# A change to a kernel

A Trainium2 kernel in Tile. Each change is traced through the code before it is run; then its result is given, and at the end why.

## The reference

~~~python
import jax, jax.numpy as jnp
from jax import lax
import numpy as np
D_MODEL = 1024
BATCH = 1
SEQ = 1024
DEPTH = 1
D_MIX = D_MODEL
SB_HEAD_DIM = 64
SB_WIDTH = D_MIX // 2
SB_HEADS = SB_WIDTH // SB_HEAD_DIM
GDN_HEAD_DIM = 128
GDN_WIDTH = D_MIX - SB_WIDTH
GDN_HEADS = GDN_WIDTH // GDN_HEAD_DIM
CONV_WIDTH = 4
CHUNK = 64
BLOCK_Q = 128
EPS = 1e-6
IN_SPLITS = (SB_WIDTH, SB_WIDTH, SB_WIDTH, SB_WIDTH,
             GDN_WIDTH, GDN_WIDTH, GDN_WIDTH, GDN_WIDTH,
             GDN_HEADS, GDN_HEADS)
D_IN = sum(IN_SPLITS)
kernel_name = "hybrid_stickbreak_gated_deltanet_block"
def rmsnorm(x, w):
    x32 = x.astype(jnp.float32)
    y = x32 * lax.rsqrt(jnp.mean(x32 * x32, axis=-1, keepdims=True) + EPS)
    return (y * w.astype(jnp.float32)).astype(x.dtype)
def l2norm(x):
    x32 = x.astype(jnp.float32)
    return x32 * lax.rsqrt(jnp.sum(x32 * x32, axis=-1, keepdims=True) + EPS)
def causal_depthwise_conv(x, w):
    k_taps, t_len = w.shape[0], x.shape[1]
    xp = jnp.pad(x, ((0, 0), (k_taps - 1, 0), (0, 0)))
    out = xp[:, 0:t_len] * w[0]
    for i in range(1, k_taps):
        out = out + xp[:, i:i + t_len] * w[i]
    return out
def stick_breaking_attention(q, k, v):
    t_len, d = q.shape[2], q.shape[3]
    scale = float(1.0 / np.sqrt(d))
    outs = []
    for blk in range(t_len // BLOCK_Q):
        start, end = blk * BLOCK_Q, (blk + 1) * BLOCK_Q
        qb = q[:, :, start:end]
        kb, vb = k[:, :, :end], v[:, :, :end]
        z = jnp.einsum('bhqd,bhkd->bhqk', qb, kb).astype(jnp.float32) * scale
        t_idx = start + jnp.arange(BLOCK_Q)
        s_idx = jnp.arange(end)
        causal = s_idx[None, :] < t_idx[:, None]
        sp = jnp.where(causal, jax.nn.softplus(z), 0.0)
        tail = lax.cumsum(sp, axis=sp.ndim - 1, reverse=True) - sp
        attn = jnp.where(causal, jnp.exp(jax.nn.log_sigmoid(z) - tail), 0.0)
        outs.append(jnp.einsum('bhqk,bhkd->bhqd', attn.astype(v.dtype), vb))
    return jnp.concatenate(outs, axis=2)
def gated_delta_chunked(q, k, v, g, beta):
    out_dtype = v.dtype
    b, h, t_len, dk = q.shape
    dv = v.shape[-1]
    n_chunks = t_len // CHUNK
    q = q.astype(jnp.float32) * float(dk ** -0.5)
    k = k.astype(jnp.float32)
    v = v.astype(jnp.float32)
    resh = lambda a: a.reshape((b, h, n_chunks, CHUNK) + a.shape[3:])
    q, k, v, g, beta = resh(q), resh(k), resh(v), resh(g.astype(jnp.float32)), resh(beta.astype(jnp.float32))
    g = lax.cumsum(g, axis=g.ndim - 1)
    incl = jnp.tril(jnp.ones((CHUNK, CHUNK), dtype=bool))
    strict = jnp.tril(jnp.ones((CHUNK, CHUNK), dtype=bool), k=-1)
    decay = jnp.exp(jnp.where(incl, g[..., :, None] - g[..., None, :], -jnp.inf))
    k_beta = k * beta[..., None]
    v_beta = v * beta[..., None]
    a_mat = jnp.where(strict, jnp.einsum('bhnid,bhnjd->bhnij', k_beta, k) * decay, 0.0)
    eye = jnp.eye(CHUNK, dtype=jnp.float32)
    rhs = jnp.concatenate([v_beta, k_beta * jnp.exp(g)[..., None]], axis=-1)
    sol = lax.linalg.triangular_solve(a_mat + eye, rhs, left_side=True, lower=True,
                                      unit_diagonal=True)
    u, w = sol[..., :dv], sol[..., dv:]
    attn_intra = jnp.where(incl, jnp.einsum('bhnid,bhnjd->bhnij', q, k) * decay, 0.0)
    def step(state, inp):
        q_c, k_c, u_c, w_c, g_c, a_c = inp
        v_new = u_c - jnp.einsum('bhcd,bhde->bhce', w_c, state)
        o_c = jnp.einsum('bhcd,bhde->bhce', q_c * jnp.exp(g_c)[..., None], state) \
            + jnp.einsum('bhij,bhje->bhie', a_c, v_new)
        g_last = g_c[..., -1]
        state = state * jnp.exp(g_last)[..., None, None] + jnp.einsum(
            'bhcd,bhce->bhde', k_c * jnp.exp(g_last[..., None] - g_c)[..., None], v_new)
        return state, o_c
    mv = lambda a: jnp.moveaxis(a, 2, 0)
    state0 = jnp.zeros((b, h, dk, dv), dtype=jnp.float32)
    _, o = lax.scan(step, state0, (mv(q), mv(k), mv(u), mv(w), mv(g), mv(attn_intra)))
    o = jnp.moveaxis(o, 0, 2).reshape(b, h, t_len, dv)
    return o.astype(out_dtype)
def setup_inputs(seed: int = 0) -> dict:
    key = jax.random.key(seed)
    ks = jax.random.split(key, 10)
    f32 = jnp.float32
    x = jax.random.normal(ks[0], (BATCH, SEQ, D_MODEL), f32)
    norm1_w = 1.0 + 0.02 * jax.random.normal(ks[1], (DEPTH, D_MODEL), f32)
    w_in = jax.random.normal(ks[2], (DEPTH, D_MODEL, D_IN), f32) * D_MODEL ** -0.5
    sb_norm_w = 1.0 + 0.02 * jax.random.normal(ks[3], (DEPTH, SB_HEAD_DIM), f32)
    gdn_conv_w = jax.random.normal(ks[4], (DEPTH, CONV_WIDTH, 3 * GDN_WIDTH), f32) * CONV_WIDTH ** -0.5
    gdn_A_log = jnp.log(jax.random.uniform(ks[5], (DEPTH, GDN_HEADS), f32, 1.0, 16.0))
    dt = jnp.exp(jax.random.uniform(ks[6], (DEPTH, GDN_HEADS), f32, float(np.log(1e-3)), float(np.log(1e-1))))
    gdn_dt_bias = dt + jnp.log(-jnp.expm1(-dt))
    gdn_norm_w = 1.0 + 0.02 * jax.random.normal(ks[7], (DEPTH, GDN_HEAD_DIM), f32)
    w_out = jax.random.normal(ks[8], (DEPTH, D_MIX, D_MODEL), f32) * D_MIX ** -0.5
    final_norm_w = 1.0 + 0.02 * jax.random.normal(ks[9], (D_MODEL,), f32)
    return {"x": x, "norm1_w": norm1_w, "w_in": w_in, "sb_norm_w": sb_norm_w,
            "gdn_conv_w": gdn_conv_w, "gdn_A_log": gdn_A_log, "gdn_dt_bias": gdn_dt_bias,
            "gdn_norm_w": gdn_norm_w, "w_out": w_out, "final_norm_w": final_norm_w}
def reference(x, norm1_w, w_in, sb_norm_w, gdn_conv_w, gdn_A_log, gdn_dt_bias,
              gdn_norm_w, w_out, final_norm_w):
    b, t_len, _ = x.shape
    split_idx = [int(s) for s in np.cumsum(IN_SPLITS)[:-1]]
    to_heads = lambda a, n, d: a.reshape(b, t_len, n, d).transpose(0, 2, 1, 3)
    for layer in range(DEPTH):
        h = rmsnorm(x, norm1_w[layer])
        proj = jnp.einsum('btd,de->bte', h, w_in[layer])
        sb_q, sb_k, sb_v, sb_z, g_q, g_k, g_v, g_z, g_b, g_a = jnp.split(proj, split_idx, axis=-1)
        o_sb = stick_breaking_attention(to_heads(sb_q, SB_HEADS, SB_HEAD_DIM),
                                        to_heads(sb_k, SB_HEADS, SB_HEAD_DIM),
                                        to_heads(sb_v, SB_HEADS, SB_HEAD_DIM))
        o_sb = rmsnorm(o_sb.transpose(0, 2, 1, 3), sb_norm_w[layer]).reshape(b, t_len, SB_WIDTH)
        o_sb = o_sb * jax.nn.silu(sb_z)
        qkv = jax.nn.silu(causal_depthwise_conv(jnp.concatenate([g_q, g_k, g_v], axis=-1),
                                                gdn_conv_w[layer]))
        gq, gk, gv = jnp.split(qkv, 3, axis=-1)
        gq = l2norm(to_heads(gq, GDN_HEADS, GDN_HEAD_DIM)).astype(x.dtype)
        gk = l2norm(to_heads(gk, GDN_HEADS, GDN_HEAD_DIM)).astype(x.dtype)
        gv = to_heads(gv, GDN_HEADS, GDN_HEAD_DIM)
        beta = jax.nn.sigmoid(g_b.astype(jnp.float32)).transpose(0, 2, 1)
        decay = (-jnp.exp(gdn_A_log[layer].astype(jnp.float32))
                 * jax.nn.softplus(g_a.astype(jnp.float32) + gdn_dt_bias[layer].astype(jnp.float32)))
        decay = decay.transpose(0, 2, 1)
        o_gdn = gated_delta_chunked(gq, gk, gv, decay, beta)
        o_gdn = rmsnorm(o_gdn.transpose(0, 2, 1, 3), gdn_norm_w[layer]).reshape(b, t_len, GDN_WIDTH)
        o_gdn = o_gdn * jax.nn.silu(g_z)
        mixed = jnp.concatenate([o_sb, o_gdn], axis=-1)
        x = x + jnp.einsum('bte,ed->btd', mixed, w_out[layer])
    return rmsnorm(x, final_norm_w)
_drawn_inputs = setup_inputs
def setup_inputs(seed=0):
    import zlib
    import numpy as np
    out = dict(_drawn_inputs(seed))
    spreads = {}
    factors = {'norm1_w': 3.154, 'sb_norm_w': 6.45, 'gdn_norm_w': 7.69, 'final_norm_w': 2.846}
    for name, (base, spread) in spreads.items():
        noise = np.random.default_rng([zlib.crc32(name.encode()), seed]).standard_normal(out[name].shape)
        drawn = base * np.exp(spread * noise) if base else spread * noise
        out[name] = __import__('jax').numpy.asarray(drawn.astype(out[name].dtype))
    for name, factor in factors.items():
        out[name] = (out[name] * factor).astype(out[name].dtype)
    return out
~~~

## The kernel

This version passes the check below. Parts that the changes do not touch are left out, as marked.

~~~python
import heapq
from contextlib import ExitStack
import numpy as np
import concourse.bass as bass
import concourse.tile as tile
from concourse import mybir
from concourse.masks import make_identity
F32 = mybir.dt.float32
F32R = mybir.dt.float32r
I32 = mybir.dt.int32
AF = mybir.ActivationFunctionType
ALU = mybir.AluOpType
AX = mybir.AxisListType
P = 128
T = 1024
D = 1024
NB = T // P
NK = D // P
SBH = 8
# ... lines 20 to 26 stand in the diff
HOPS = {"A": 145, "G": 75, "P": 197, "V": 130, "S": 900}
TO_PE = 70
PORT = 60
def _rsqrt(V, pool, y, a, n, tag):
    u = pool.tile([P, n], F32, tag=tag, name=tag) if pool else tag
    V.tensor_scalar(y.bitcast(I32), a.bitcast(I32), -0.5, float(0x5F3759DF), ALU.mult, ALU.add)
    for _ in range(3):
        V.scalar_tensor_tensor(u, y, -0.5, y, ALU.mult, ALU.mult)
        V.tensor_tensor(u, u, a, ALU.mult)
        r = V.scalar_tensor_tensor(y, u, 1.5, y, ALU.add, ALU.mult)
    return r
def _rsqrt1(V, y, a, h, u):
    V.tensor_scalar(y.bitcast(I32), a.bitcast(I32), -0.5, float(0x5F3759DF), ALU.mult, ALU.add)
    V.tensor_scalar(h, a, -0.5, None, ALU.mult)
    for _ in range(3):
        V.scalar_tensor_tensor(u, y, h, y, ALU.mult, ALU.mult)
        V.scalar_tensor_tensor(y, u, 1.5, y, ALU.add, ALU.mult)
class Op:
    def __init__(self, eng, ins, cost, prio, seq, table):
        self.eng, self.ins, self.cost, self.prio, self.seq, self.table = eng, ins, cost, prio, seq, table
        self.waits, self.ready, self.end, self.users, self.followers, self.begun = 0, 0.0, None, [], [], False
        self.port = False
class Region:
    def __init__(self, shape, space, before):
        self.free = int(np.prod(shape[1:]))
        self.space = space
        n = 1 if space == bass.MemoryType.PSUM else 4 * self.free if space == "SB" else -(-self.free * shape[0] // 16)
        self.writer = np.full(n, -1, np.int64)
        self.mark = np.zeros(n, bool)
        self.reads, self.ops, self.before, self.prev, self.held = [], [], before, None, False
    def ids(self, ap):
# ... lines 58 to 61 left out
        if self.space == "SB":
            p0 = off // self.free
            first = np.arange(p0 // 32, (p0 + ap.ap[0][1] - 1) // 32 + 1) * self.free + off % self.free
            dims = [(s, n) for s, n in ap.ap[1:] if s]
        else:
            first = np.array([off])
            if dims and dims[-1][0] == 1 and dims[-1][1] % 16 == 0:
                dims[-1] = (16, dims[-1][1] // 16)
        for s, n in dims:
            first = np.add.outer(first, s * np.arange(n)).ravel()
# ... lines 72 to 74 left out
class Pool:
    def __init__(self, ck, pool, space="SB", before=()):
        self.ck, self.pool, self.space, self.before = ck, pool, space, list(before)
        self.slots, self.all, self.last = {}, [], {}
    def tile(self, shape, dtype, name, tag=None, bufs=1, turn=False):
        if tag is None:
            t = self.pool.tile(shape, dtype, name=name)
        else:
            t = self.pool.tile(shape, dtype, tag=tag, bufs=bufs, name=name)
        key = tag or name
        slots = self.slots.setdefault(key, [])
        before = list(self.before)
        if len(slots) == bufs:
            old = slots[0] if turn else next((r for r in slots if r.idle(self.ck.now)), slots[0])
            slots.remove(old)
            before += old.ops
        r = Region(shape, self.space, before)
        r.prev = self.last.get(key)
        self.last[key] = r
        slots.append(r)
        self.all.append(r)
        self.ck.regions[t.tensor.name] = r
        return t
    def room(self, tag, bufs):
        slots = self.slots.get(tag, ())
        return len(slots) < bufs or any(r.idle(self.ck.now) for r in slots)
    def ops(self):
        return [o for r in self.all for o in r.ops]
class Model:
    def __init__(self, engines):
        self.now, self.events, self.seq = 0.0, [], 0
        self.regions = {}
        self.heads = {e: [] for e in "VAGS"}
        self.busy = {e: False for e in "VAGS"}
        self.order = {e: [] for e in "VAGS"}
        self.pe, self.pe_busy, self.pe_began, self.table, self.dma = [], False, 0.0, None, 0.0
        self.prio, self.pe_rows = 0, 128
        self.held = {"V": 0.0, "G": 0.0}
        for e, real in engines.items():
            setattr(self, e, Recorder(self, e, real))
    def at(self, t, f, *args):
        self.seq += 1
        heapq.heappush(self.events, (t, self.seq, f, args))
    def hold(self, held, *tiles):
        for t in tiles:
            self.regions[t.tensor.name].held = held
    def advance(self):
        t, _, f, args = heapq.heappop(self.events)
# ... lines 123 to 206 left out
    def start(self, eng):
# ... lines 208 to 219 left out
        if op.port:
            wait = max(0.0, self.held["G" if eng == "V" else "V"] - self.now)
# ... lines 222 to 232 left out
    def pull(self):
        if self.pe and not self.pe_busy and not self.pe[0].waits:
# ... lines 235 to 237 left out
            at = max(self.now, op.ready, self.pe_began + op.load)
# ... lines 239 to 250 left out
class Recorder:
    def __init__(self, model, eng, real):
        self.model, self.eng, self.real = model, eng, real
# ... lines 254 to 270 left out
    if eng == "V" and name in ("tensor_scalar", "tensor_copy") and outs[0].space != bass.MemoryType.PSUM and outs[0].shape[-1] % 2 == 0:
# ... lines 272 to 308 left out
class Stream:
    def __init__(self, gen, prio, other):
        self.gen, self.prio, self.other = gen, prio, other
        self.waits, self.gate = [], None
    def ready(self, ck):
        if self.gate and not self.gate():
            return False
        return all(o.end is not None and o.end + HOPS[o.eng] + TO_PE <= ck.now for o in self.waits)
# ... lines 317 to 329 left out
        ck.prio = s.other
# ... lines 331 to 343 left out
def block(tc, xT_d, x_d, n1_d, wE_d, wC_d, conv_d, alog_d, dtb_d, mixw_d, wo_d, fnw_d, out_d):
    nc = tc.nc
    ck = Model({"V": nc.vector, "A": nc.scalar, "G": nc.gpsimd, "P": nc.tensor, "S": nc.sync})
    V, A, G, TE, S = ck.V, ck.A, ck.G, ck.P, ck.S
    with ExitStack() as top:
# ... lines 349 to 355 left out
        ps = open_pool("ps", bass.MemoryType.PSUM)
        def pst(tag, bufs):
            return ps.tile([P, 512], F32, tag=tag, bufs=bufs, name=tag)
        pp = lambda: pst("pp", 2)
        pc = lambda: pst("pc", 1)
        pz = lambda: pst("pz", 4)
        po = lambda: pst("po", 1)
        step = cst.tile([P, 512], F32, name="step")
# ... lines 364 to 392 left out
        pr = open_pool("pr", side="right")
# ... lines 394 to 397 left out
        s0 = open_pool("s0", ctx=s0_ctx)
        s1 = open_pool("s1", ctx=s1_ctx, side="right")
        class Columns:
            def __init__(self, e):
                self.e, self.raw, self.hl = e, [], []
            def load(self):
                ck.prio, prio = WEIGHTS, ck.prio
                for u in range(2):
                    r = pr.tile([P, 512], F32, tag="wer", bufs=2, name="wer")
                    S.dma_start(r, wE_d[self.e, :, u * 512:u * 512 + 512])
                    self.raw.append(r)
                ck.prio = prio
            def split(self):
                ck.prio, prio = WEIGHTS, ck.prio
                r = self.raw[len(self.hl)]
                h = pr.tile([P, 4, P], F32R, tag="weh", bufs=3, name="weh")
                l = pr.tile([P, 4, P], F32R, tag="wel", bufs=3, name="wel")
                hf = h.rearrange("p k e -> p (k e)")
                A.activation(hf, r, AF.Copy)
                G.tensor_tensor(l.rearrange("p k e -> p (k e)"), r, hf.bitcast(F32), ALU.subtract)
                self.hl.append((h, l))
                ck.prio = prio
        def mm3(out, lh, ll, rh, rl, start, stop):
            TE.matmul(out, lh, rh, start=start, stop=False)
            TE.matmul(out, lh, rl, start=False, stop=False)
            TE.matmul(out, ll, rh, start=False, stop=stop)
        sm = at_.tile([P, 384], F32, tag="sg2", name="sm")
        ones, triu = [at_.tile([P, P * n], F32, tag=f"sg{n - 1}", name="one")[:, 0:P] for n in (1, 2)]
# ... lines 426 to 431 stand in the diff
            n = 3 - len(tags)
            t = [at_.tile([P, n, 512], F32R, tag=tag, bufs=bufs, name="xt") for tag, bufs in tags]
            return t[0][:, 0, :], t[-1][:, n - 1, :]
        rows = (("v2a", 2), ("cc", 2), ("cc", 2), ("sg7", 1))
        xt = {"1": [sums([t]) for t in (("kh", 1), ("kl", 1), ("q2", 1), ("v2a", 2))],
              "2": [sums(t) for t in [[("ah", 2), ("al", 2)], [("ah", 2), ("al", 2)], [("sg6", 1), ("sg5", 1)], [("sg4", 1), ("sg3", 1)]]]}
        lower, upper = slice(0, 512), slice(512, T)
        xt["4"] = [(xh[:, k, upper], xl[:, k, upper]) for k in range(4)]
        qp = [pp(), pp(), pz(), pz(), pz(), pz(), pc(), po()]
        for _ in range(8):
# ... lines 442 to 448 stand in the diff
            V.tensor_tensor(c[:, 1, :], w[:, 0:n], c[:, 0, :].bitcast(F32), ALU.subtract)
            return c
        raw, cols0 = {}, {}
        korder = (0, 4, 1, 5, 2, 6, 3, 7)
        for k in korder:
            r = raw[k] = s0.tile([P, T], F32, tag="r", bufs=NK, name="r")
            n1k = n1[:, k:k + 1]
            for u in range(1 if k else 2):
                hs = slice(512 * u, T if k else 512 * u + 512)
                S.dma_start(r[:, hs], xT_d[k * P:(k + 1) * P, hs])
                if u == 0:
                    cols0[k] = columns(k, 0)
                if k == 0 and u == 0:
                    S.dma_start(n1, n1_d)
                if k > 3:
                    A.activation(r[:, upper], r[:, upper], AF.Copy, scale=n1k)
                    A.activation(xh[:, k, lower], r[:, lower], AF.Copy, scale=n1k)
                    A.activation(xh[:, k, upper], r[:, upper], AF.Copy)
                    V.scalar_tensor_tensor(xl[:, k, lower], r[:, lower], n1k, xh[:, k, lower].bitcast(F32), ALU.mult, ALU.subtract)
                    V.tensor_tensor(xl[:, k, upper], r[:, upper], xh[:, k, upper].bitcast(F32), ALU.subtract)
                else:
                    A.activation(xh[:, k, hs], r[:, hs], AF.Copy, scale=n1k)
                    V.scalar_tensor_tensor(xl[:, k, hs], r[:, hs], n1k, xh[:, k, hs].bitcast(F32), ALU.mult, ALU.subtract)
            for b in range(6):
                bs = slice(b * P, (b + 1) * P)
                mm3(qp[b][:, 0:264], xh[:, k, bs], xl[:, k, bs], cols0[k][:, 0, :], cols0[k][:, 1, :], k == 0, k == 7)
        S.dma_start(alog, alog_d.partition_broadcast(P))
        S.dma_start(dtb, dtb_d.partition_broadcast(P))
        for b in range(6, NB):
# ... lines 478 to 492 stand in the diff
        _rsqrt(V, None, rstd, ssx, NB, ux)
# ... lines 494 to 507 stand in the diff
            ck.prio = COMBINED
            V.tensor_tensor(b11, b12, b11, ALU.subtract)
# ... lines 510 to 515 stand in the diff
        def first(f, *args, **kw):
            ck.prio, prio = BANK, ck.prio
            f(*args, **kw)
            ck.prio = prio
        VT = [dict(tag=t, bufs=n) for t, n in (('kt', 2), ('sqh', 1), ('wer', 2), ('kt', 2), ('wer', 2))]
        def v_evac(pt, b, col, h0):
            src = pt[:, col:col + 256].rearrange("p (h d) -> p h d", d=SBD)
            v2 = pr.tile([P, 4, 2, SBD], F32R, **VT[(b + h0 // 4) % 5], name="v2e")
            A.activation(v2[:, :, 0, :], src, AF.Copy, scale=rstd[:, b:b + 1])
            V.scalar_tensor_tensor(v2[:, :, 1, :], src, rstd[:, b:b + 1], v2[:, :, 0, :].bitcast(F32), ALU.mult, ALU.subtract)
            S.dma_start(v_s[b, :, h0:h0 + 4, :, :].bitcast(F32), v2.bitcast(F32))
        def diagonal(g):
            dg = at_.tile([P, 2, P], F32, tag="oe", bufs=2, name="dg")
            V.tensor_tensor(dg, ident.unsqueeze(1).to_broadcast([P, 2, P]),
                            rstd[:, 2 * g:2 * g + 2].unsqueeze(2).to_broadcast([P, 2, P]), ALU.mult)
            return dg
        def row_scale(half, dgs):
            rp = pz()
            for g, dg in enumerate(dgs):
                TE.matmul(rp[:, 256 * g:256 * g + 256], ones, dg.rearrange("p b t -> p (b t)"), start=True, stop=True)
            V.tensor_copy(rbc[:, 512 * half:512 * half + 512], rp)
        for b in range(NB):
            pt = qp[b]
            if b < 3:
                pt = pr.tile([P, 264], F32, tag="weh", bufs=3, name="vr")
# ... lines 541 to 543 left out
        def values(n):
            pt = (pp, pp, pz, pz, pz, pc, po, pp)[n]()
            b = (n + 4) % NB
            bs = slice(b * P, (b + 1) * P)
            for k in range(NK):
                mm3(pt[:, 0:256], xh[:, k, bs], xl[:, k, bs], cols1[k][:, 0, :], cols1[k][:, 1, :], k == 0, k == NK - 1)
                if n > 3 and k % 2:
                    yield
            v_evac(pt, b, 0, 4)
        for n in range(4):
            for _ in values(n):
# ... lines 555 to 560 left out
        gd = open_pool("gd", ctx=gdn_ctx, before=s0.ops())
        gi, xinv = [], []
        def inverse_tiles():
            s1_ctx.close()
            gi.append(open_pool("gi", ctx=gdn_ctx, before=s1.ops(), side="right"))
            xinv.extend(gi[0].tile([P, 4, P], F32, name=f"xinv{i}") for i in range(2))
# ... lines 567 to 573 stand in the diff
        def decays(me):
            n32 = GH * NB
            V.tensor_tensor(xg, ga[:, :, 4:8].rearrange("p c h -> p h c"), dtb.unsqueeze(2).to_broadcast([P, GH, NB]), ALU.add)
            V.scalar_tensor_tensor(ab, xg, -1.0, xg, ALU.mult, ALU.max)
            A.activation(ug, ab, AF.Exp, scale=-1.0)
            A.activation(ea, alog, AF.Exp)
            V.tensor_scalar(y1, ug, 2.0, None, ALU.add)
# ... lines 581 to 583 left out
            V.tensor_scalar(hn, y2, 1.0 / 17.0, 1.0 / 15.0, ALU.mult, ALU.add)
            for c in (13.0, 11.0, 9.0, 7.0, 5.0, 3.0, 1.0):
                V.tensor_tensor(hn, hn, y2, ALU.mult)
                V.tensor_scalar(hn, hn, 1.0 / c, None, ALU.add)
            V.tensor_tensor(hn, hn, y1, ALU.mult)
            V.tensor_scalar(xg, xg, 0.0, None, ALU.max)
            V.scalar_tensor_tensor(hn, hn, 2.0, xg, ALU.mult, ALU.add)
            r = V.scalar_tensor_tensor(hn, hn, -1.0, ea.unsqueeze(2).to_broadcast([P, GH, NB]), ALU.mult, ALU.mult)
            hf = hn.rearrange("p h c -> p (h c)")
            yield r
            gp = pz()
            TE.matmul(gp[:, 0:n32], triu, hf, start=True, stop=True)
            TE.matmul(gp[:, n32:2 * n32], ones, hf, start=True, stop=True)
# ... lines 597 to 602 stand in the diff
            V.tensor_tensor(gl, gl, fl(cum), ALU.subtract)
            V.tensor_scalar(gl, gl, 0.0, None, ALU.min)
            A.activation(fl(gsc["kd"]), gl, AF.Exp)
            yield V.tensor_scalar(gsc["neg"], gsc["eg"], -1.0, None, ALU.mult)
            ct = pz()
            TE.transpose(ct[0:n32, 0:P], fl(cum), ident)
            TE.transpose(ct[0:n32, P:2 * P], fl(gsc["eg"]), ident)
# ... lines 610 to 612 left out
            yield
            me.other = DECAYS
            for h in range(GH):
                for g in range(2):
# ... lines 617 to 625 stand in the diff
            me.other = DELTA + 0.7
            flags["dec"] = True
        def k_evac(i):
            def evac(pt, half):
                hs = slice(half * 512, (half + 1) * 512)
                lo = pr.tile([P, 512], F32R, tag="kt", bufs=2, name="kt")
                kt = lo.bitcast(F32)
                first(V.tensor_tensor, kt, pt, rbc[:, hs], ALU.mult)
                hi = pr.tile([P, 512], F32R, tag="sqh", bufs=1, name="sqh")
                A.activation(hi, kt, AF.Copy)
                G.tensor_tensor(lo, kt, hi.bitcast(F32), ALU.subtract)
                S.dma_start(qk_s[4 + i, 0, :, hs].bitcast(F32), hi.bitcast(F32))
                return S.dma_start(qk_s[4 + i, 1, :, hs].bitcast(F32), lo.bitcast(F32))
            return evac
        def q_evac(i):
            def evac(pt, half):
# ... lines 642 to 649 stand in the diff
        gate7 = []
        def z_evac(i):
            n = (i + 4) % NK
            def evac(pt, half):
                hs = slice(half * 512, (half + 1) * 512)
                zt = pr.tile([P, 512], F32, tag="kt", bufs=2, name="zt")
                first(V.tensor_tensor, zt, pt, rbc[:, hs], ALU.mult)
                zs = pr.tile([P, 512], F32, tag="sqh", bufs=1, name="zs")
                A.activation(zs, zt, AF.Sigmoid)
                r = G.tensor_tensor(zt, zt, zs, ALU.mult)
                if i == NK - 1:
                    gate7.append(zt)
                    return r
# ... lines 663 to 672 stand in the diff
                ac = pre[:, 3:515]
                if half == 0:
                    V.memset(pre[:, 0:3], 0.0)
                else:
                    A.activation(pre[:, 0:3], edge, AF.Copy)
                first(V.tensor_tensor, ac, pt, rbc[:, half * 512:(half + 1) * 512], ALU.mult)
                if half == 0:
                    A.activation(edge, pre[:, 512:515], AF.Copy)
# ... lines 681 to 688 stand in the diff
                    dst = gst[h]["kq"][half][:, :, 1 - kind, :]
                ac = ac.rearrange("p (c t) -> p c t", c=4)
# ... lines 691 to 734 stand in the diff
            for step in ORDER:
                if step[0] == "G" and len(step) == 2:
                    h = int(step[1])
# ... lines 738 to 785 stand in the diff
                        if k < 3:
                            yield
                    if n == 0:
                        u, v = [gd.tile([P, 512], F32, tag="kn", bufs=4, turn=True, name="wc1") for _ in range(2)]
                        ck.hold(True, u, v)
                        first(A.activation, u, bank, AF.Copy)
                    elif n == 1:
                        first(V.tensor_tensor, v, bank, u, ALU.add)
                    elif n == 3:
                        first(V.tensor_tensor, u, bank, v, ALU.add)
                    else:
# ... lines 797 to 806 stand in the diff
                            for i in range(2):
                                S.dma_start(r[:, i, :], xT_d[(k + i) * P:(k + i + 1) * P, upper])
                                A.activation(xh[:, k + i, upper], r[:, i, :], AF.Copy, scale=n1[:, k + i:k + i + 1])
                                V.scalar_tensor_tensor(xl[:, k + i, upper], r[:, i, :], n1[:, k + i:k + i + 1], xh[:, k + i, upper].bitcast(F32), ALU.mult, ALU.subtract)
                    yield
                pairs[0] -= 1
                if not pairs[0]:
                    flags["sums"] = True
                return nxt
# ... lines 816 to 831 stand in the diff
                        yield lambda: ps.room("pp", 2)
                        pt = pp()
                        for k in range(NK):
                            n = 8 * half + k
                            if n == 2:
                                nxt = take()
                                load(nxt, 2)
                            if n == 8:
                                split(nxt, 1)
                            if n == 12:
                                split(nxt, 2)
                            h, l = cols.hl[k // 4]
                            mm3(pt, h[:, k % 4, :], l[:, k % 4, :], xh[:, k, hs], xl[:, k, hs], k == 0, k == NK - 1)
                            if k < NK - 1:
                                yield
# ... lines 847 to 856 stand in the diff
                        yield
                if nxt is None:
                    nxt = take()
                    if nxt is None and todo:
                        yield lambda: any(ok() for _, ok in todo)
                        nxt = take()
                    load(nxt, 2)
                    split(nxt, 2)
# ... lines 865 to 868 left out
        def delta_pre():
            yield lambda: "v0" in flags
            yield from decays(pre)
            for h in range(GH):
                yield from until(f"G{h}1")
                yield lambda: h < 2 or f"c{2 * h - 3}" in flags
                yield from gdn_norms(h)
# ... lines 876 to 879 left out
        def delta_late():
# ... lines 881 to 889 left out
            fl = lambda t: t.rearrange("p h c -> p (h c)")
# ... lines 891 to 902 left out
        def delta_scan():
# ... lines 904 to 915 left out
            fl = lambda t: t.rearrange("p h c -> p (h c)")
# ... lines 917 to 919 left out
        def gdn_norms(h):
            ss = gd.tile([P, NB], F32, tag="ss", name="ss")
            kns = []
            for g in range(2):
                kns.append(gd.tile([P, 4, P], F32, tag="kn", bufs=4, turn=True, name="kn"))
# ... lines 925 to 957 left out
        def gdn_pre(h, g):
            kq, mr2b = gst[h]["kq"][g], gst[h, g]["mr2b"]
# ... lines 960 to 969 left out
        def gdn_late(h, g):
            st = gst[h, g]
            kq, vt, nk = gst[h]["kq"][g], gst[h]["vt"], st["nk"]
            nkv = gd.tile([P, 4, P], F32, tag="nkv", bufs=2, turn=True, name="nkv")
            S.dma_start(nkv, cum_s[1, h, 4 * g:4 * g + 4].partition_broadcast(P))
            at = gd.tile([P, 4, P], F32, tag="at", bufs=2, turn=True, name="at")
# ... lines 976 to 1029 left out
        def gdn_inv(h):
            nms = [gst[h, g]["nm"] for g in range(2)]
            nm = lambda r, c, cols: nms[c // 4][r, c % 4, cols]
            W = xinv[2]
# ... lines 1034 to 1079 left out
        def gdn_chain(h, g):
            st = gst[h, g]
            kq, kn, nkv, at = gst[h]["kq"][g], st["kn"], st["nkv"], st["at"]
# ... lines 1083 to 1086 left out
            for j in range(4):
                c = 4 * g + j
                bank = pc()
# ... lines 1090 to 1133 left out
        def attention():
            yield lambda: "dec" in flags and "sums" in flags
            for i in range(2):
                ccs.append(at_.tile([P, T + 1], F32, tag="cc", bufs=2, name="cc"))
# ... lines 1138 to 1183 left out
        def pair(h, p):
# ... lines 1185 to 1249 left out
        def factors():
            for j, p in [(0, 3), (1, 3), (2, 3)] + [(3, p) for p in range(4)]:
# ... lines 1252 to 1254 left out
                src, dst = [(d[j] if j < 3 else d[j, p]).rearrange("p h t -> (p h t)" if j < 3 else "h t -> (h t)").rearrange("(q f) -> q f", f=m) for d in (ss_s, rs_s)]
# ... lines 1256 to 1271 left out
            wh, wl = [pool.tile([P, D], F32R, name=f"wo{n}{k}") for n in "hl"]
# ... lines 1273 to 1352 left out
        def product():
            ys = {}
            for b, half in halves():
# ... lines 1356 to 1360 left out
                last = b == NB - 1
# ... lines 1362 to 1369 left out
                for n, k in [(n, k) for n in range(len(parts)) for k in ks]:
# ... lines 1371 to 1378 left out
                    pt = ys[b, n]
# ... lines 1380 to 1406 left out
        fill = Stream(projections(), 100, RESULT)
# ... lines 1408 to 1416 left out
def kernel(x, norm1_w, w_in, sb_norm_w, gdn_conv_w, gdn_A_log, gdn_dt_bias, gdn_norm_w, w_out, final_norm_w):
# ... lines 1418 to 1422 left out
    args = [nc.dram_tensor(n, a.shape, mybir.dt.from_np(a.dtype), kind="ExternalInput").ap() for n, a in arrays.items()]
    args.append(nc.dram_tensor("out", (T, D), F32, kind="ExternalOutput").ap())
# ... lines 1425 to 1442 left out
~~~

## The check

Each version is built for the chip and then run in the instruction-level simulator with its race detector on. The run must end, and the outputs must be finite and agree with the reference within bounds. A version can fail by a data race, a semaphore race, a deadlock, NaN or inf, wrong values, a read of memory that it has not written, or a refusal by the build. The simulator fills memory that was never written with NaN and refuses most reads of bytes that still belong to an earlier tile. Tile gives a tile its slot at its first write; tiles of one tag take their slots in the order in which the code first writes them, while other ready work may be reordered; a deadlock over slots is found when the kernel is built.

## Change 1, to the kernel above

~~~diff
--- before.py
+++ after.py
@@ -20,7 +20,7 @@
 SBD = 64
 GH = 4
 EPS = 1e-6
-ORDER = "Wq0 Wk0 Wq2 Wk2 G0 G1 G2 G3 z0 z1 z2 z3 z4 z5 z6 z7".split()
+ORDER = "G01+G00 a0+a1 a2+a3 G02+k0 G11 k1 G10 G12 k2 G2 k3 G3 z0 z1 z2 z3 z4 z5 z6 z7".split()
 WINDOWS = 6
 OUT_WEIGHTS, DELTA, WEIGHTS, COMBINED, BANK, WINDOW, OUTPUT, RESULT, DECAYS = -1, 0, 2, 3, 5, 10, 12, 20, 25
 SAME = 130
@@ -426,6 +426,7 @@
         ga = sm[:, 0:64].rearrange("p (b e) -> p b e", e=8)
         xg, ab, ug, y1, y2, hn = [sm[:, 64 + 32 * i:96 + 32 * i].rearrange("p (h c) -> p h c", h=GH) for i in range(6)]
         gl, ssx, ux, ea = sm[:, 256:288], sm[:, 288:296], sm[:, 296:304], sm[:, 304:308]
+        ncum = sm[:, 308:340].rearrange("p (h c) -> p h c", h=GH)
         V.memset(ones, 1.0)
         G.affine_select(triu, ones, pattern=[[1, P]], compare_op=ALU.is_ge, fill=0.0, base=0, channel_multiplier=-1)
         def sums(tags):
@@ -442,7 +443,8 @@
             TE.matmul(qp[7][:, 0:P], ident, ident, start=True, stop=True)
         def columns(k, part):
             n = 264 - 8 * part
-            w = s0.tile([P, 264], F32, tag="w", bufs=7, name="w")
+            last = part == 1 and k == NK - 1
+            w = (pr if last else s0).tile([P, 264], F32, **(dict(tag="wel", bufs=3) if last else dict(tag="w", bufs=7)), name="w")
             c = (s0, s1)[part].tile([P, 2, n], F32R, tag="c", bufs=NK, name="c")
             S.dma_start(w[:, 0:n], wC_d[:, k, 264 * part:264 * part + n])
             A.activation(c[:, 0, :], w[:, 0:n], AF.Copy)
@@ -478,15 +480,15 @@
             bs = slice(b * P, (b + 1) * P)
             for k in korder:
                 mm3(qp[b][:, 0:264], xh[:, k, bs], xl[:, k, bs], cols0[k][:, 0, :], cols0[k][:, 1, :], k == 0, k == 7)
+        cols1 = []
         for b in range(NB):
+            if b == 5:
+                cols1 = [columns(k, 1) for k in range(NK)]
             tag, bufs = rows[b % 4]
             xr = at_.tile([P, T], F32, tag=tag, bufs=bufs, name="xr")
             S.dma_start(xr, x_d[b * P:(b + 1) * P, :])
             A.activation(xr, xr, AF.Square, accum_out=ssx[:, b:b + 1])
         xt["3"] = [sums([t]) for t in rows]
-        ck.prio = 1
-        cols1 = [columns(k, 1) for k in range(NK)]
-        ck.prio = 0
         S.dma_start(conv, conv_d)
         S.dma_start(mixw, mixw_d)
         V.tensor_scalar(ssx, ssx, 1.0 / D, EPS, ALU.mult, ALU.add)
@@ -494,14 +496,14 @@
         V.tensor_scalar(rs8, rstd, 0.125, None, ALU.mult)
         V.tensor_scalar(ns8, rstd, -0.125, None, ALU.mult)
         def hilo(dst, src, scale):
-            ck.prio = COMBINED
+            ck.prio, prio = COMBINED, ck.prio
             if scale is None:
                 A.activation(dst[0], src, AF.Copy)
                 V.tensor_tensor(dst[1], src, dst[0].bitcast(F32), ALU.subtract)
             else:
                 A.activation(dst[0], src, AF.Copy, scale=scale)
                 V.scalar_tensor_tensor(dst[1], src, scale, dst[0].bitcast(F32), ALU.mult, ALU.subtract)
-            ck.prio = 0
+            ck.prio = prio
         for k in range(4):
             b11, b12, b21, b22 = raw[k][:, lower], raw[k][:, upper], raw[k + 4][:, lower], raw[k + 4][:, upper]
             na, nb = n1[:, k:k + 1], n1[:, k + 4:k + 5]
@@ -510,6 +512,7 @@
             V.scalar_tensor_tensor(b12, b12, na, b22, ALU.mult, ALU.subtract)
             V.scalar_tensor_tensor(b22, b11, na, b22, ALU.mult, ALU.subtract)
             V.scalar_tensor_tensor(b21, b21, nb, b22, ALU.mult, ALU.add)
+            ck.prio = 0
             hilo(xt["1"][k], b11, na)
             hilo(xt["2"][k], b22, None)
             hilo(xt["3"][k], b12, None)
@@ -567,7 +570,7 @@
             xinv.append(gi[0].tile([P, NB, 64], F32, name="w64"))
             for t in xinv:
                 G.memset(t, 0.0)
-        edge = gd.tile([P, 3], F32, name="edge")
+        edges = gd.tile([P, 2, 3], F32, name="edge")
         flags = {"v0": True}
         gst = {}
         busy = {**{f"w{b}": 0 for b in range(NB)}, "T": 0, "al": 0, "po": 0, "oe": 0}
@@ -597,6 +600,7 @@
             cum = gsc["cum"]
             fl = lambda t: t.rearrange("p h c -> p (h c)")
             V.tensor_copy(fl(cum), gp[:, 0:n32])
+            V.tensor_scalar(fl(ncum), fl(cum), -1.0, None, ALU.mult)
             V.tensor_copy(gl, gp[:, n32:2 * n32])
             A.activation(fl(gsc["eg"]), fl(cum), AF.Exp)
             A.activation(fl(gsc["egl"]), gl, AF.Exp)
@@ -617,9 +621,9 @@
                     hc = slice(4 * g, 4 * g + 4)
                     dt = gd.tile([P, 4, P], F32, tag="dt", bufs=4, turn=True, name="dt")
                     S.dma_start(dt, cum_s[0, h, hc].partition_broadcast(P))
-                    G.tensor_tensor(dt, dt, cum[:, h, hc].unsqueeze(2).to_broadcast([P, 4, P]), ALU.subtract)
-                    G.affine_select(dt, dt, pattern=[[0, 4], [1, P]], compare_op=ALU.is_ge, fill=-1e4, base=0, channel_multiplier=-1)
-                    A.activation(dt, dt, AF.Exp)
+                    for j in range(4):
+                        A.activation(dt[:, j, :], dt[:, j, :], AF.Exp, bias=ncum[:, h, 4 * g + j:4 * g + j + 1])
+                    G.affine_select(dt, dt, pattern=[[0, 4], [1, P]], compare_op=ALU.is_ge, fill=0.0, base=0, channel_multiplier=-1)
                     S.dma_start(dt_s[h, g], dt)
                     yield
             A.activation(gsc["beta"], ga[:, :, 0:4].rearrange("p c h -> p h c"), AF.Sigmoid)
@@ -642,8 +646,8 @@
                 hs = slice(half * 512, (half + 1) * 512)
                 hi = pr.tile([P, 512], F32R, tag="sqh", bufs=1, name="sqh")
                 lo = pr.tile([P, 512], F32R, tag="kt", bufs=2, name="kt")
-                A.activation(hi, pt, AF.Copy)
-                V.tensor_tensor(lo, pt, hi.bitcast(F32), ALU.subtract)
+                first(A.activation, hi, pt, AF.Copy)
+                first(V.tensor_tensor, lo, pt, hi.bitcast(F32), ALU.subtract)
                 S.dma_start(qk_s[i, 0, :, hs].bitcast(F32), hi.bitcast(F32))
                 return S.dma_start(qk_s[i, 1, :, hs].bitcast(F32), lo.bitcast(F32))
             return evac
@@ -663,10 +667,10 @@
                 return S.dma_start(gate_s[n, :, hs], zt)
             return evac
         def g_evac(h, kind):
-            if kind == 1:
-                gst[h] = dict(kq=[])
+            st = gst.setdefault(h, dict(kq={}))
+            edge = edges[:, kind % 2]
             if kind == 2:
-                gst[h]["vt"] = gd.tile([P, NB, P], F32, tag="vt", name="vt")
+                st["vt"] = gd.tile([P, NB, P], F32, tag="vt", name="vt")
             wv = conv[:, 4 * kind + h, :]
             def evac(pt, half):
                 pre = gd.tile([P, 515], F32, tag="pre", bufs=2, name="pre")
@@ -681,8 +685,8 @@
                 first(A.activation, pt, pre[:, 0:512], AF.Copy, scale=wv[:, 0:1])
                 for i in range(1, 4):
                     first(V.scalar_tensor_tensor, ac if i == 3 else pt, pre[:, i:i + 512], wv[:, i:i + 1], pt, ALU.mult, ALU.add)
-                if kind == 1:
-                    gst[h]["kq"].append(gd.tile([P, 4, 2, P], F32, tag="kq", bufs=5, name="kq"))
+                if kind < 2 and half not in st["kq"]:
+                    st["kq"][half] = gd.tile([P, 4, 2, P], F32, tag="kq", bufs=5, name="kq")
                 if kind == 2:
                     dst = gst[h]["vt"][:, 4 * half:4 * half + 4, :]
                 else:
@@ -691,44 +695,63 @@
                 A.activation(dst, ac, AF.Sigmoid)
                 return G.tensor_tensor(dst, dst, ac, ALU.mult)
             return evac
+        def block_of(name):
+            n = int(name[1])
+            return {"k": n, "G": 4 + 4 * int(name[-1]) + n, "z": 16 + (n + 4) % NK, "a": 24 + n}[name[0]]
+        def evac_of(name):
+            n = int(name[1])
+            return g_evac(n, int(name[2])) if name[0] == "G" else {"k": k_evac, "z": z_evac, "a": q_evac}[name[0]](n)
         class Pair:
-            def __init__(self, kind, i):
-                self.names = [f"{kind}{i}", f"{kind}{i + 1}"]
-                self.evacs = [{"k": k_evac, "q": q_evac}[kind](i + n) for n in range(2)]
-                self.e = {"k": 0, "q": 24}[kind] + i
-                self.hl, self.a, self.s = [], [], None
+            def __init__(self, names):
+                self.names = names
+                self.evacs, self.hl, self.a, self.s = [], [], [], None
             def load(self):
                 ck.prio, prio = WEIGHTS, ck.prio
-                t = gd.tile([P, 2, 512], F32, tag="kq", bufs=5, name="wp")
-                ck.hold(True, t)
-                S.dma_start(t.rearrange("p a n -> p (a n)"), wE_d[self.e + len(self.a) // 2])
-                self.a += [t[:, 0, :], t[:, 1, :]]
+                e = block_of(self.names[len(self.a) // 2])
+                if not self.a:
+                    t = gd.tile([P, 2, 512], F32, tag="vt", name="wp")
+                    S.dma_start(t.rearrange("p a n -> p (a n)"), wE_d[e])
+                    self.tiles = [t]
+                    self.a += [t[:, 0, :], t[:, 1, :]]
+                else:
+                    for i in range(2):
+                        t = gd.tile([P, 512], F32, tag="nkv", bufs=2, turn=True, name="wp")
+                        S.dma_start(t, wE_d[e, :, 512 * i:512 * i + 512])
+                        self.tiles.append(t)
+                        self.a.append(t)
+                ck.hold(True, *self.tiles)
                 ck.prio = prio
+            def sums(self):
+                if self.s is None:
+                    ck.prio, prio = WEIGHTS, ck.prio
+                    a11, a12, a21, a22 = self.a
+                    s1, s2 = self.s = [gd.tile([P, 512], F32, tag="at", bufs=2, turn=True, name="ws") for _ in range(2)]
+                    ck.hold(True, s1, s2)
+                    V.tensor_tensor(s1, a21, a22, ALU.add)
+                    V.tensor_tensor(s2, a11, s1, ALU.subtract)
+                    V.tensor_tensor(a21, a21, a11, ALU.subtract)
+                    self.src = [a11, s2, a12, a21, a22, s1, s2]
+                    ck.prio = prio
             def split(self):
                 ck.prio, prio = WEIGHTS, ck.prio
                 a11, a12, a21, a22 = self.a
                 n = len(self.hl)
                 if n == 1:
-                    s = gd.tile([P, 2, 512], F32, tag="kq", bufs=5, name="ws")
-                    ck.hold(True, s)
-                    s1, s2 = s[:, 0, :], s[:, 1, :]
-                    V.tensor_tensor(s1, a21, a22, ALU.add)
-                    V.tensor_tensor(s2, a11, s1, ALU.subtract)
-                    V.tensor_tensor(a21, a21, a11, ALU.subtract)
-                    self.s = s
-                    self.src = [a11, s2, a12, a21, a22, s1, s2]
+                    self.sums()
                 src = self.src[n] if n else a11
                 h = pr.tile([P, 4, P], F32R, tag="weh", bufs=3, name="weh")
                 l = pr.tile([P, 4, P], F32R, tag="wel", bufs=3, name="wel")
                 hf = h.rearrange("p k e -> p (k e)")
                 A.activation(hf, src, AF.Copy)
-                G.tensor_tensor(l.rearrange("p k e -> p (k e)"), src, hf.bitcast(F32), ALU.subtract)
+                V.tensor_tensor(l.rearrange("p k e -> p (k e)"), src, hf.bitcast(F32), ALU.subtract)
                 self.hl.append((h, l))
                 if n == 2:
                     V.tensor_tensor(self.src[6], a12, self.src[6], ALU.add)
-                    ck.hold(False, a11)
+                    ck.hold(False, self.tiles[0])
                 if n == 4:
-                    ck.hold(False, a21)
+                    ck.hold(False, *self.tiles[1:])
+                if n == 6:
+                    ck.hold(False, *self.s)
                 ck.prio = prio
         def projections():
             todo = []
@@ -738,48 +761,44 @@
                     todo += [(f"G{h}{kind}", (lambda h=h: h < 2 or f"i{2 * h - 4}" in flags)) for kind in (1, 0, 2)]
                 else:
                     todo.append((step, lambda: True))
-            pairs = [sum(step[0] == "W" for step in ORDER)]
+            pairs = [sum("+" in step for step in ORDER)]
             def take():
                 for n, (name, ok) in enumerate(todo):
                     if ok():
                         del todo[n]
-                        if name[0] == "W":
-                            return name, Pair(name[1], int(name[2]))
-                        if name[0] == "G":
-                            e = 4 + 4 * int(name[2]) + int(name[1])
-                        else:
-                            e = 16 + (int(name[1]) + 4) % NK
-                        cols = Columns(e)
+                        if "+" in name:
+                            return name, Pair(name.split("+"))
+                        cols = Columns(block_of(name))
                         cols.load()
                         return name, cols
                 return None
             def load(nxt, n):
-                while nxt and nxt[0][0] == "W" and len(nxt[1].a) < 2 * n:
+                while nxt and "+" in nxt[0] and len(nxt[1].a) < 2 * n:
                     nxt[1].load()
             def split(nxt, n):
                 while nxt and len(nxt[1].hl) < n:
                     nxt[1].split()
-            def pair(name, p):
+            def pair(p):
                 part = lambda k0, hs: lambda k: (xh[:, k0 + k, hs], xl[:, k0 + k, hs])
                 b = [part(0, lower), lambda k: xt["2"][k], part(4, lower), lambda k: xt["3"][k],
                      lambda k: xt["4"][k], lambda k: xt["1"][k], part(4, upper)]
                 nxt = None
                 for n in range(7):
                     if n < 5:
-                        split((name, p), n + 3)
+                        split((None, p), n + 3)
                     if n == 1:
                         nxt = take()
                         load(nxt, 1)
-                    if n == 4:
+                    if n == 3:
                         load(nxt, 2)
+                    if n == 5 and nxt and "+" in nxt[0]:
+                        nxt[1].sums()
                     if n > 4:
                         split(nxt, n - 4)
-                    if n in (2, 5):
-                        yield lambda: ps.room("po", 1)
-                        bank = po()
-                    else:
-                        yield lambda: ps.room("pp", 2)
-                        bank = pp()
+                    tag, bufs = {2: ("pz", 4), 4: ("pz", 4), 5: ("po", 1), 6: ("pc", 1)}.get(n, ("pp", 2))
+                    yield lambda: ps.room(tag, bufs)
+                    bank = pst(tag, bufs)
+                    ck.hold(True, bank)
                     for k in range(4):
                         h, l = p.hl[n]
                         mm3(bank, h[:, k, :], l[:, k, :], *b[n](k), k == 0, k == 3)
@@ -797,10 +816,13 @@
                         if n == 5:
                             first(V.tensor_tensor, v, bank, v, ALU.add)
                         first(V.tensor_tensor, bank, bank, v if n == 6 else u, ALU.add)
+                        if n < 5:
+                            p.evacs.append(evac_of(p.names[n // 4]))
                         i, half = {2: (0, 0), 4: (1, 0), 5: (1, 1), 6: (0, 1)}[n]
                         flags[p.names[i] + ".0" * (1 - half)] = p.evacs[i](bank, half)
+                    ck.hold(False, bank)
                     if n == 6:
-                        ck.hold(False, u, v, p.s)
+                        ck.hold(False, u, v)
                     if n == 4 and pairs[0] == 1:
                         for k in range(0, 4, 2):
                             r = gd.tile([P, 2, 512], F32, tag="kq", bufs=5, name="xb")
@@ -816,16 +838,18 @@
             nxt = take()
             load(nxt, 2)
             split(nxt, 2)
+            dgs = [diagonal(0), diagonal(1)]
             for n in range(4, NB):
-                if n in (4, 6):
-                    row_scale(n // 2 - 2, [diagonal(n - 4), diagonal(n - 3)])
                 yield from values(n)
+                if n < 6:
+                    row_scale(n - 4, dgs)
+                    dgs = [diagonal(2), diagonal(3)]
             inverse_tiles()
             while nxt:
                 name, cols = nxt
                 fill.prio = 100
-                if name[0] == "W":
-                    nxt = yield from pair(name, cols)
+                if "+" in name:
+                    nxt = yield from pair(cols)
                 else:
                     for half in range(2):
                         hs = slice(half * 512, (half + 1) * 512)
@@ -847,10 +871,7 @@
                         if half == 0:
                             if name[0] == "G" and name[2] == "2":
                                 yield lambda: name[1] == "0" or f"q{2 * int(name[1]) - 1}" in flags
-                            if name[0] == "G":
-                                ev = g_evac(int(name[1]), int(name[2]))
-                            else:
-                                ev = z_evac(int(name[1]))
+                            ev = evac_of(name)
                         if half and name[0] == "G" and name[1] > "1":
                             yield lambda: f"c{2 * int(name[1]) - 4}" in flags
                         flags[name if half else name + ".0"] = ev(pt, half)
~~~

### Trace

1. Hunks in order.
 - `ORDER`: new pairs `G01+G00`, `a0+a1`, `a2+a3`, `G02+k0`; k1 to k3 become single blocks.
 - `ncum`: a view of `sm`, columns 308:340.
 - `columns`: the last part-1 `w` goes to pool `pr`, tag `wel`.
 - `cols1`: built at b == 5, without priority 1.
 - `hilo`: restores the caller's priority; `ck.prio = 0` is set before its calls.
 - `edges`: [P, 2, 3] replaces `edge`.
 - `decays`: `ncum` is written, Exp takes it as bias, and the mask moves after Exp with fill 0.0.
 - `q_evac`: both ops run through `first`.
 - `g_evac`: `kq` becomes a dict and the edge is chosen by `kind % 2`.
 - `Pair`: tiles move to `vt`, `nkv` and `at`; the low part moves from G to V.
 - `pair`: banks pz, pz, po, pc for n = 2, 4, 5, 6, with hold.
 - Preamble: diagonals are built early, `row_scale` follows values 4 and 5.

2. Does `ncum` overlap anything? The six views end at 64 + 192 = 256; `gl` is 256:288, `ssx` 288:296, `ux` 296:304, `ea` 304:308. `ncum` ends at 340, inside 384. It is written by `V.tensor_scalar(fl(ncum), fl(cum), -1.0, None, ALU.mult)` before the loop reads it. The later read of `ga` for `gsc["beta"]` already keeps `sm` alive past that loop, so its lifetime is not extended.

3. `columns(7, 1)`: `w` is 264 floats in a `wel` slot of 512 floats. Its readers, `A.activation(c[:, 0, :], ...)` and the subtract, are issued at once. Fifteen others rotate through 7 slots of `s0`, each read at once. `cols1` is complete before `values(0)`. `hilo` changes priorities only.

4. Edge sharing. The pair `G01+G00` evacuates (0,0), (1,0), (1,1), (0,1). Kind 1 writes `edges[:, 1]` at n = 2, kind 0 writes `edges[:, 0]` at n = 4 and reads it at n = 5, and kind 1 reads its own at n = 6. With one edge the n = 4 write would have destroyed kind 1's values. G02 uses edge 0 after G00 has finished, so the two columns suffice.

5. `kq` dict. n = 2 creates `kq[0]`, n = 4 finds it, n = 5 creates `kq[1]`, n = 6 finds it. `gst[h]["kq"][g]` indexes a dict by integer as it did a list. In the last pair, two `xb` tiles of tag `kq` join head 0's two: four of five.

6. Can weight tiles deadlock on their slots?
 - `vt`, one slot: a11 and a12 have their last read in split index 2, reached at n = 0 (`split((None, p), n + 3)`). The next pair loads there at n = 1.
 - `nkv`, two slots: a21 and a22 end with split index 4, reached at n = 2; the next load is at n = 3.
 - `at`, two slots: s1 and s2 end with split index 6, reached at n = 4; the next `sums()` is at n = 5.
 - `weh`/`wel`, three slots: at n = 6 factor 6 and the next pair's 0 and 1 make three.
 - In `G02+k0`, `g_evac` takes `vt` at n = 2, after its weights' last reads.
 Each old tile's readers precede the new tile's first write in the code.

7. Banks. Could a second stream take `pc` while n = 6 holds it between its yields? `gdn_chain` calls `bank = pc()`, but it needs `vt`, made by G02 in the last pair; where its flags are awaited is left out. Which banks `gdn_inv` and `gdn_norms` use is also left out. No printed line shows a cycle.

8. Names. `block_of("G01")` is 4 + 4 + 0 = 8, equal to the old formula; `a0` is 24 and `k0` is 0. The flags `q0` to `q3` from projections become `a0` to `a3`; most of attention's waits are left out. G12 now really waits for `q1`, set in left-out code.

9. `row_scale`. `dgs` fills the two `oe` slots. After values(4), `row_scale(0, dgs)` reads both, and then diagonals 2 and 3 replace them; after values(5), `row_scale(1, dgs)` writes the upper half of `rbc`. A third set is made and never read, which only costs time. Every pair evacuation that reads `rbc` comes later, so both halves are written.

10. The mask in `decays`. The old lines were: subtract, `G.affine_select(... fill=-1e4 ...)`, then Exp. The Exp thus saw only kept entries t >= p, where cum[t] - cum[p] <= 0, or about -1e4. The new lines are `A.activation(dt[:, j, :], dt[:, j, :], AF.Exp, bias=ncum[...])` and then the select with fill 0.0. The bias is a [P, 1] SBUF operand and func(in + bias) is the form the Trainium skill gives for ACTIVATE, so the operand is legal. The kept values agree with the old ones.

11. What does Exp now see where t < p? The argument is cum[t] - cum[p], and `cum` is a running sum of negative decays across 128 tokens, so it is positive. Size: `norm1_w` is scaled by 3.154 and `w_in` has standard deviation 1/32, so g_a has a spread near 3.15. `gdn_dt_bias` lies about between -6.9 and -2.25; at -4.5 the mean softplus is near 0.18. A runs from 1 to 16; at 8.5 the mean decay is about 1.5 per token. At p = 127, t = 0 the argument is near 127 * 1.5 = 190. fp32 exp overflows above about 88.7.

12. Does any line clamp that argument? `gl` has `ALU.min` against 0, but `dt` has no such line between its load and its Exp. So `dt[127, j, 0]` becomes inf for any head with mean decay above about 0.7. Four heads and eight chunks are drawn; at least one passes that bound almost surely. This is independent of scheduling.

13. Does the inf reach the output? `affine_select` with fill 0.0 replaces those entries; as a selection it leaves finite `dt`, and `S.dma_start(dt_s[h, g], dt)` follows it. If it is a true select, later products are clean and only the intermediate is inf. Whether the simulator objects to an inf written by an instruction rests on the check, which counts NaN or inf on the way as a failure form.

14. Weighing. Slots, edges, banks and names show no fault in printed lines. The riskiest new access is the unmasked Exp in `decays`, where overflow follows from the input scales on every schedule. If only the final output is tested for finiteness, the select closes it and the version would pass; otherwise inf is met inside `decays`, before the first G pair has a consumer. The forecast is an inf on the way, with a pass as the main alternative and a slot or bank deadlock in left-out streams as a smaller one.

Verdict before the run: it produces NaN or inf (chance of passing: 36 in 100).

### Result

The version produced NaN or inf.

~~~text
NonfiniteError: dt.float32@dt_981_set:[[512, 128], [1, 128]]_acted has 6303 nonfinite elements, 38.470458984375%
~~~

## Trying a fix

Steps 11 and 12 found it: the access [[512, 128], [1, 128]] is one `dt[:, j, :]`; 6303 of its 16384 elements, 38.47%, overflow, within the 8128 entries t < p. The repair must mask before Exp, low enough that adding positive `ncum` still underflows; the bias form stays.

~~~diff
--- before.py
+++ after.py
@@ -622,7 +622,7 @@
                     dt = gd.tile([P, 4, P], F32, tag="dt", bufs=4, turn=True, name="dt")
                     S.dma_start(dt, cum_s[0, h, hc].partition_broadcast(P))
+                    G.affine_select(dt, dt, pattern=[[0, 4], [1, P]], compare_op=ALU.is_ge, fill=-1e5, base=0, channel_multiplier=-1)
                     for j in range(4):
                         A.activation(dt[:, j, :], dt[:, j, :], AF.Exp, bias=ncum[:, h, 4 * g + j:4 * g + j + 1])
-                    G.affine_select(dt, dt, pattern=[[0, 4], [1, P]], compare_op=ALU.is_ge, fill=0.0, base=0, channel_multiplier=-1)
                     S.dma_start(dt_s[h, g], dt)
                     yield
~~~

Kept entries still give cum[t] - cum[p], at most zero. Masked ones give -1e5 plus at most a few thousand, so Exp returns 0.0, and no fill is needed afterwards. Instruction count and tiles stay the same; only the order of G and A work changes. The remaining risk is a fault that this early stop hid. A pass is the likelier outcome. Chance of passing: 82 in 100.

The patched version passed the check.

The run confirms that masking before the Exp removes the nonfinite values and that no other failure stood behind them in the simulator; the patched version was not run on a chip. The patch cures the fault: Exp no longer sees a masked positive argument. It keeps the bias form and takes back only the late position and zero fill of the mask. No other printed Exp needs the same repair.

## Why change 1 failed

The deciding rule is that a mask protects an Exp only if it comes before it. It follows from the code's order and from the check, which refuses a nonfinite intermediate. Before the change, the select with `fill=-1e4` stood ahead of the Exp and kept its arguments at or below zero.

On a chip (not run), inf would be overwritten by 0.0 if the select is a plain replacement; harm is unsettled.

The trace in hindsight. Steps 10 to 12 decided it, and they hold. The estimate in step 11, 127 * 1.5 ≈ 190, is for a mid-range head. At an even rate the reported count fits overflow from a lag of about 16 tokens, or roughly 5.5 per token, within reach of larger draws of A and bias.

The result settles step 13's doubt: an inf that a later select would replace still fails the check. Steps 7 and 8 rested partly on left-out lines (`gdn_chain`'s flags, attention's waits); the patched version keeps those changes and passes in the simulator, so no deadlock appeared there.

To carry over. When a change moves a mask from before an Exp to after it, work out the largest argument on the masked side with the test's input scales; here the check refuses an inf in an intermediate even if a later fill replaces it.
